# A change to a kernel

A Trainium2 kernel in Tile. Each change is traced through the code before it is run; then its result is given, and at the end why.

## The inputs

From the reference program:

~~~python
D_MODEL = 1024
BATCH = 1
SEQ = 256
DEPTH = 2
N_A = DEPTH // 2
N_B = DEPTH - N_A
D_FF = ((8 * D_MODEL // 3 + 127) // 128) * 128
FFN_RES_SCALE = 0.5
D_A = 2 * D_MODEL
CHUNK = 128
SGU_GROUPS = 8
SGU_GROUP_DIM = D_A // SGU_GROUPS
SB_HEADS = 16
SB_HEAD_DIM = D_MODEL // SB_HEADS
SB_KV_HEADS = 4
SB_GROUP = SB_HEADS // SB_KV_HEADS
Q_BLOCK = 128
NORM_EPS = 1e-6
LN_EPS = 1e-5
kernel_name = "yoco_gmlp_stickbreak_macaron"
_drawn_inputs = setup_inputs
def setup_inputs(seed: int = 0) -> dict:
    key = jax.random.key(seed)
    ks = jax.random.split(key, 20)
    f32 = jnp.float32
    nrm = lambda k, shape, fan_in: jax.random.normal(k, shape, f32) * (fan_in ** -0.5)
    gain = lambda k, shape: 1.0 + 0.02 * jax.random.normal(k, shape, f32)
    HD = SB_HEADS * SB_HEAD_DIM
    KVD = SB_KV_HEADS * SB_HEAD_DIM
    return {
        "x": jax.random.normal(ks[0], (BATCH, SEQ, D_MODEL), f32),
        "ffn_norm": gain(ks[1], (DEPTH, 2, D_MODEL)),
        "ffn_w_in": nrm(ks[2], (DEPTH, 2, D_MODEL, 2 * D_FF), D_MODEL),
        "ffn_w_out": nrm(ks[3], (DEPTH, 2, D_FF, D_MODEL), D_FF),
        "mix_norm": gain(ks[4], (DEPTH, D_MODEL)),
        "a_w_in": nrm(ks[5], (N_A, D_MODEL, 2 * D_A), D_MODEL),
        "a_ln_g": gain(ks[6], (N_A, D_A)),
        "a_ln_b": 0.02 * jax.random.normal(ks[7], (N_A, D_A), f32),
        "a_w_s": 0.5 * nrm(ks[8], (N_A, SGU_GROUPS, CHUNK, CHUNK), CHUNK),
        "a_b_s": gain(ks[9], (N_A, SGU_GROUPS, CHUNK)),
        "a_w_out": nrm(ks[10], (N_A, D_A, D_MODEL), D_A),
        "kv_norm": gain(ks[11], (D_MODEL,)),
        "w_kv": nrm(ks[12], (D_MODEL, 2 * KVD), D_MODEL),
        "b_w_q": nrm(ks[13], (N_B, D_MODEL, HD), D_MODEL),
        "b_w_o": nrm(ks[14], (N_B, HD, D_MODEL), HD),
        "final_norm": gain(ks[15], (D_MODEL,)),
    }
def setup_inputs(seed=0):
    import zlib
    import numpy as np
    out = dict(_drawn_inputs(seed))
    spreads = {}
    factors = {'ffn_norm': 3.791,
     'mix_norm': 4.031,
     'a_ln_g': 33.464,
     'a_ln_b': 32.377,
     'a_b_s': 5.034,
     'kv_norm': 21.57,
     'final_norm': 8.105}
    for name, (base, spread) in spreads.items():
        noise = np.random.default_rng([zlib.crc32(name.encode()), seed]).standard_normal(out[name].shape)
        drawn = base * np.exp(spread * noise) if base else spread * noise
        out[name] = __import__('jax').numpy.asarray(drawn.astype(out[name].dtype))
    for name, factor in factors.items():
        out[name] = (out[name] * factor).astype(out[name].dtype)
    return out
~~~

## The kernel

This version passes the check below.

~~~python
from contextlib import ExitStack
import concourse.bass as bass
import concourse.tile as tile
from concourse import mybir
from concourse.masks import make_identity
from concourse._compat import with_exitstack
F32 = mybir.dt.float32
F32R = mybir.dt.float32r
I32 = mybir.dt.int32
AF = mybir.ActivationFunctionType
ALU = mybir.AluOpType
PSUM = bass.MemoryType.PSUM
P = 128
T = 256
D = 1024
KC = D // P
DFF = 2816
NPAIR = DFF // 256
DA = 2048
UNIT = 1024
RMS_EPS = 1e-6
LN_EPS = 1e-5
RAW_AHEAD = 7
SPLIT_AHEAD = 5
WARM = 6, 10
ATT_STEPS = (
    "z0 p0 q2 z1 t0 z2 p1 v0 p2 t1 z3 v1 t2 q3 p3 z4 p4 y o0 z5 v2 "
    "t3 o1 p5 z6 v3 p6 t4 o2 z7 v4 t5 o3 p7 v5 t6 o4 v6 t7 o5 v7 o6 o7"
)
class Weights:
    def __init__(self, tc, raw_pool, hi_pool, lo_pool):
        self.nc = tc.nc
        self.keep_order = tc.keep_in_program_order
        self.strict = False
        self.behind = 0
        self.piece = UNIT
        self.pools = raw_pool, hi_pool, lo_pool
        self.sources = []
        self.raw = {}
        self.parts = {}
        self.loaded = 0
        self.split = 0
    def add(self, source):
        self.sources.append(source)
        return len(self.sources) - 1
    def order(self, ins):
        return self.keep_order(ins) if self.strict else ins
    def run_to(self, load, split):
        nc = self.nc
        while self.loaded < min(load, len(self.sources)):
            i = self.loaded
            raw = self.pools[0].tile([P, UNIT], F32, tag="raw", name=f"raw{i}")
            src = self.sources[i]
            view = raw if len(src.shape) == 2 else raw.rearrange("p (k c) -> p k c", k=src.shape[1])
            nc.sync.dma_start(view, src)
            self.raw[i] = raw
            self.loaded += 1
        while self.split < min(split, len(self.sources)):
            i = self.split
            raw = self.raw.pop(i)
            hi = self.pools[1].tile([P, UNIT], F32R, tag="whi", name=f"whi{i}")
            lo = self.pools[2].tile([P, UNIT], F32R, tag="wlo", name=f"wlo{i}")
            for c in range(0, UNIT, self.piece):
                cc = slice(c, c + self.piece)
                ins = nc.scalar.copy(hi[:, cc], raw[:, cc])
                self.order(ins)
                ins = nc.vector.tensor_sub(lo[:, cc], raw[:, cc], hi[:, cc].bitcast(F32))
                self.order(ins)
                if self.behind:
                    self.keep_order(ins)
                    self.behind -= 1
            self.parts[i] = hi, lo
            self.split += 1
    def get(self, i, inner):
        self.run_to(i + 1 + RAW_AHEAD, i + 1 + min(SPLIT_AHEAD, 2 + i // 2))
        hi, lo = self.parts.pop(i)
        if inner == UNIT:
            return hi, lo
        return tuple(t.rearrange("p (k c) -> p k c", c=inner) for t in (hi, lo))
@with_exitstack
def trunk(
    ctx: ExitStack,
    tc: tile.TileContext,
    x,
    ffn_norm,
    ffn_w_in,
    ffn_w_out,
    mix_norm,
    a_w_in,
    a_ln_g,
    a_ln_b,
    a_w_s,
    a_b_s,
    a_w_out,
    kv_norm,
    w_kv,
    b_w_q,
    b_w_o,
    final_norm,
    out,
):
    nc = tc.nc
    x = x[0]
    out = out[0]
    const = ctx.enter_context(tc.tile_pool(name="const", bufs=1))
    act = ctx.enter_context(tc.tile_pool(name="act", bufs=1))
    rawp = ctx.enter_context(tc.tile_pool(name="rawp", bufs=7))
    hip = ctx.enter_context(tc.tile_pool(name="hip", bufs=9))
    lop = ctx.enter_context(tc.tile_pool(name="lop", bufs=9))
    hp = ctx.enter_context(tc.tile_pool(name="hp", bufs=4))
    scr = ctx.enter_context(tc.tile_pool(name="scr", bufs=8))
    small = ctx.enter_context(tc.tile_pool(name="small", bufs=3))
    pg = ctx.enter_context(tc.tile_pool(name="pg", bufs=4, space=PSUM))
    py = ctx.enter_context(tc.tile_pool(name="py", bufs=4, space=PSUM))
    def gbank(name):
        return pg.tile([P, 512], F32, tag="pg", name=name)
    def ybank(name):
        return py.tile([P, 512], F32, tag="py", name=name)
    def scratch(name, width=512):
        return scr.tile([P, width], F32, tag="scr", name=name, padded_shape=[P, 516])
    def mm3(o, a, b, first, last):
        (ah, al), (bh, bl) = a, b
        nc.tensor.matmul(o, al, bh, start=first, stop=False, skip_group_check=True)
        nc.tensor.matmul(o, ah, bl, start=False, stop=False, skip_group_check=True)
        nc.tensor.matmul(o, ah, bh, start=False, stop=last, skip_group_check=True)
    def split(o_hi, o_lo, src):
        nc.scalar.copy(o_hi, src)
        nc.vector.tensor_sub(o_lo, src, o_hi.bitcast(F32))
    U_STEPS = [("in", 0), ("in", 1)]
    for j in range(2, 8):
        U_STEPS += [("in", j), ("mix", j - 2)]
        if j >= 3:
            U_STEPS += [("out", j - 3)]
    U_STEPS += [("mix", 6), ("out", 5), ("mix", 7), ("out", 6), ("out", 7)]
    W = Weights(tc, rawp, hip, lop)
    def cols(w, c0, kh):
        return w[kh * 512 : (kh + 1) * 512, c0 : c0 + 256].rearrange("(k p) c -> p k c", p=P)
    def rows(w, r0):
        return w[r0 : r0 + P, :]
    def plan_in_out(n, ins, w_out):
        steps = {}
        for j in range(n + 1):
            if j < n:
                steps["in", j] = [[W.add(cols(w, c0 + 256 * j, kh)) for w, c0 in ins] for kh in range(2)]
            if j:
                steps["out", j - 1] = [W.add(rows(w_out, 256 * (j - 1) + P * m)) for m in range(2)]
        return steps
    def plan_ffn(i, s):
        return plan_in_out(NPAIR, [(ffn_w_in[i, s], 0), (ffn_w_in[i, s], DFF)], ffn_w_out[i, s])
    plan00 = plan_ffn(0, 0)
    plan_v = [[W.add(cols(a_w_in[0], DA + 256 * j, kh)) for kh in range(2)] for j in range(8)]
    plan_u = {}
    for step in U_STEPS:
        kind, j = step
        if kind == "in":
            plan_u[step] = [W.add(cols(a_w_in[0], 256 * j, kh)) for kh in range(2)]
        elif kind == "out":
            plan_u[step] = [W.add(rows(a_w_out[0], 256 * j + P * m)) for m in range(2)]
    plan01 = plan_ffn(0, 1)
    plan_kv = [[W.add(cols(w_kv, 256 * j, kh)) for kh in range(2)] for j in range(2)]
    plan10 = plan_ffn(1, 0)
    plan_q = [[W.add(cols(b_w_q[0], 256 * j, kh)) for kh in range(2)] for j in range(4)]
    plan_o = [W.add(rows(b_w_o[0], P * b)) for b in range(8)]
    plan11 = plan_ffn(1, 1)
    xin = {}
    for hf in range(2):
        for tt in range(2):
            xin[tt, hf] = scratch(f"xin{tt}{hf}")
            nc.sync.dma_start(xin[tt, hf], x[tt * P : (tt + 1) * P, hf * 512 : (hf + 1) * 512])
        W.run_to(2 + 2 * hf, 0)
    ROWS = [[("ffn", ffn_norm.rearrange("a b (c p) -> (a b c) p", p=P))]]
    ROWS.append(
        [
            ("mix", mix_norm.rearrange("a (c p) -> (a c) p", p=P)),
            ("kv", kv_norm.rearrange("(c p) -> c p", p=P)),
            ("lng", a_ln_g.rearrange("a (c p) -> (a c) p", p=P)),
            ("lnb", a_ln_b.rearrange("a (c p) -> (a c) p", p=P)),
        ]
    )
    gT = [const.tile([P, sum(a.shape[0] for _, a in r)], F32, name=f"gT{i}") for i, r in enumerate(ROWS)]
    rowsb = [const.tile([t.shape[1], P], F32, name=f"rows{i}") for i, t in enumerate(gT)]
    gain_at = {}
    for i, group in enumerate(ROWS):
        r0 = 0
        for name, ap in group:
            n = ap.shape[0]
            gain_at[name] = gT[i], r0
            r0 += n
    def load_gains(i):
        for name, ap in ROWS[i]:
            r0 = gain_at[name][1]
            nc.scalar.dma_start(rowsb[i][r0 : r0 + ap.shape[0], :], ap)
    load_gains(0)
    ident = const.tile([P, P], F32, name="ident")
    make_identity(nc, ident)
    ones = const.tile([P, P], F32, name="ones")
    nc.vector.memset(ones, 1.0)
    table = const.tile([P, 1], F32, name="table")
    nc.scalar.activation(table, ones[:, :1], AF.Silu)
    def warm_up(n):
        bank = gbank("warm")
        for _ in range(n):
            W.order(nc.tensor.matmul(bank[:, :P], ones, ones, start=True, stop=True))
    def transpose_gains(i):
        n = gT[i].shape[1]
        pgain = gbank(f"pgain{i}")
        nc.tensor.transpose(pgain[:, :n], rowsb[i], ident[:n, :n])
        nc.vector.tensor_copy(gT[i], pgain[:, :n])
    def gain(name, i):
        t, c = gain_at[name]
        return t[:, c + i : c + i + 1]
    xT = act.tile([P, KC, T], F32, name="xT")
    xnh = act.tile([P, KC, T], F32R, name="xnh")
    xnl = act.tile([P, KC, T], F32R, name="xnl")
    acc = act.tile([P, T], F32, name="acc")
    rb = act.tile([P, T], F32, name="rb")
    rT = act.tile([P, 2], F32, name="rT")
    diag = act.tile([P, 2, P], F32, name="diag")
    def prepare(d, gains, sq=True):
        for (name, i), h, l in gains:
            g = gain(name, i * KC + d)
            W.order(nc.scalar.activation(h[:, d, :], xT[:, d, :], AF.Copy, scale=g))
            W.order(
                nc.vector.scalar_tensor_tensor(
                    l[:, d, :], xT[:, d, :], g, h[:, d, :].bitcast(F32), ALU.mult, ALU.subtract
                )
            )
        if sq:
            square(d)
    def square(d):
        if d == 0:
            nc.scalar.activation(acc, xT[:, d, :], AF.Square)
        else:
            s = scratch(f"sq{d}", T)
            nc.scalar.activation(s, xT[:, d, :], AF.Square)
            nc.gpsimd.tensor_add(acc, acc, s)
    eps = const.tile([P, 1], F32, name="eps")
    nc.vector.memset(eps, RMS_EPS)
    def newton(o, root, v, w):
        nc.vector.reciprocal(o, root)
        nc.vector.tensor_mul(w, o, o)
        nc.vector.scalar_tensor_tensor(w, w, -0.5, v, ALU.mult, ALU.mult)
        nc.vector.scalar_tensor_tensor(o, w, 1.5, o, ALU.add, ALU.mult)
    class Rms:
        def __init__(self, tag):
            self.tag = tag
        def columns(self):
            self.bank = ybank(f"pst{self.tag}")
            p = self.bank[:, T : T + 2]
            for tt in range(2):
                nc.tensor.matmul(
                    p[:, tt : tt + 1], acc[:, tt * P : (tt + 1) * P], ones[:, :1], start=True, stop=True
                )
            v = small.tile([P, 2], F32, tag="var", name=f"var{self.tag}")
            w = small.tile([P, 2], F32, tag="root", name=f"root{self.tag}")
            nc.scalar.activation(w, p, AF.Sqrt, scale=1.0 / D, bias=eps)
            tc.keep_in_program_order(nc.vector.tensor_scalar(v, p, 1.0 / D, RMS_EPS, ALU.mult, ALU.add))
            newton(rT, w, v, w)
            for tt in range(2):
                nc.vector.tensor_scalar_mul(diag[:, tt, :], ident, rT[:, tt : tt + 1])
            W.behind = 1
        def rows(self):
            nc.tensor.matmul(self.bank[:, :T], ones, diag, start=True, stop=True)
            nc.scalar.copy(rb, self.bank[:, :T])
            W.strict = False
    def load_x(hf):
        for d in range(hf * 4, hf * 4 + 4):
            ptr = ybank(f"ptr{d}")
            for tt in range(2):
                W.order(
                    nc.tensor.transpose(
                        ptr[:, tt * P : (tt + 1) * P], xin[tt, hf][:, (d % 4) * P : (d % 4 + 1) * P], ident
                    )
                )
            if d % 2:
                W.order(nc.vector.tensor_copy(xT[:, d, :], ptr[:, :T]))
            else:
                W.order(nc.scalar.copy(xT[:, d, :], ptr[:, :T]))
        for d in range(hf * 4, hf * 4 + 4):
            prepare(d, [(("ffn", 0), xnh, xnl)], False)
            if d % 2 == 0:
                s = scratch(f"sqx{d}", T) if d else acc
                nc.gpsimd.tensor_mul(s, xT[:, d, :], xT[:, d, :])
                if d:
                    nc.gpsimd.tensor_add(acc, acc, s)
            if d == 2:
                W.piece = 512
                W.run_to(0, 1)
                W.piece = UNIT
        W.run_to(0, 2)
        for d in range(hf * 4 + 1, hf * 4 + 4, 2):
            square(d)
    W.strict = True
    warm_up(WARM[0])
    transpose_gains(0)
    load_x(0)
    warm_up(WARM[1])
    def bc2(ap):
        return ap.unsqueeze(1).broadcast_to([P, 2, ap.shape[1]])
    def pair(ap):
        return ap.rearrange("p (m t) -> p m t", m=2)
    class Residual:
        def __init__(self, tag):
            self.banks = [ybank(f"y{tag}{i}") for i in range(4)]
        def at(self, d):
            return self.banks[d // 2][:, (d % 2) * T : (d % 2 + 1) * T]
        def add(self, w, h, first, last, ds=range(KC)):
            for d in ds:
                mm3(
                    self.at(d), tuple(t[:, d * P : (d + 1) * P] for t in w), h, first and d % 2 == 0, last
                )
    def close(y, tail, head, scale, gains):
        w, h = tail[0]
        y.add(w, h, False, False, range(head))
        for d in range(KC):
            for n, (w, h) in enumerate(tail):
                if n or d >= head:
                    y.add(w, h, False, n == len(tail) - 1, [d])
            nc.vector.scalar_tensor_tensor(
                xT[:, d, :], y.at(d), scale, xT[:, d, :], ALU.mult, ALU.add
            )
            prepare(d, gains)
    def project(outs, ids, xs, mid={}, by_bank=False):
        groups = []
        for kh in range(2):
            group = [(kh, b, i) for b, i in zip(outs, ids[kh])]
            groups += [[g] for g in group] if by_bank else [group]
        for n, group in enumerate(groups):
            ws = [(kh, b, W.get(i, 256)) for kh, b, i in group]
            for k4 in range(4):
                for kh, b, w in ws:
                    k = kh * 4 + k4
                    for m in range(2):
                        mm3(
                            b[:, m * T : (m + 1) * T],
                            tuple(t[:, k4, m * P : (m + 1) * P] for t in w),
                            tuple(t[:, k, :] for t in xs),
                            k == 0 and m == 0,
                            k == KC - 1,
                        )
            if n + 1 in mid:
                mid[n + 1]()
    def project_rows(o, ids, xs, mid={}):
        for kh in range(2):
            w = W.get(ids[kh], 256)
            for k4 in range(4):
                k = kh * 4 + k4
                for tt in range(2):
                    mm3(
                        o[:, tt * T : (tt + 1) * T],
                        tuple(t[:, k, tt * P : (tt + 1) * P] for t in xs),
                        tuple(t[:, k4, :] for t in w),
                        k == 0 and tt == 0,
                        k == KC - 1,
                    )
            if kh + 1 in mid:
                mid[kh + 1]()
    XN = (xnh, xnl)
    def ffn_in(tag, j, ids, mid={}, by_bank=False):
        banks = [gbank(f"g{tag}_{j}"), gbank(f"u{tag}_{j}")]
        project(banks, ids, XN, mid, by_bank)
        gs = scratch(f"gs{tag}_{j}")
        us = scratch(f"us{tag}_{j}")
        nc.vector.tensor_mul(pair(gs), pair(banks[0]), bc2(rb))
        nc.scalar.activation(gs, gs, AF.Silu)
        nc.vector.tensor_mul(pair(us), pair(banks[1]), bc2(rb))
        nc.vector.tensor_mul(us, us, gs)
        hh = hp.tile([P, 512], F32R, tag="hh", name=f"hh{tag}_{j}")
        hl = hp.tile([P, 512], F32R, tag="hl", name=f"hl{tag}_{j}")
        split(hh, hl, us)
        return hh, hl
    def chunk(h, m):
        return tuple(t[:, m * T : (m + 1) * T] for t in h)
    def ffn(tag, plan, gains, mid={}, by_bank=False, extra={}):
        hs = {0: ffn_in(tag, 0, plan["in", 0], mid, by_bank), 1: ffn_in(tag, 1, plan["in", 1])}
        y = Residual(tag)
        for j in range(NPAIR - 2):
            h = hs.pop(j)
            for m in range(2):
                y.add(W.get(plan["out", j][m], UNIT), chunk(h, m), j == 0 and m == 0, False)
            if j in extra:
                extra[j]()
            hs[j + 2] = ffn_in(tag, j + 2, plan["in", j + 2])
        tail = [
            (W.get(plan["out", j][m], UNIT), chunk(hs[j], m)) for j in (NPAIR - 2, NPAIR - 1) for m in range(2)
        ]
        y.add(*tail[0], False, False)
        close(y, tail[1:], 6, 0.5, gains)
    sgu = ExitStack()
    sg = sgu.enter_context(tc.tile_pool(name="sgu", bufs=1))
    wsT = sg.tile([P, 8, P], F32, name="wsT")
    bias = sg.tile([P, 16, P], F32, name="bias")
    wsbs = sg.tile([P, 2, UNIT], F32, tag="vsb", name="wsbs", padded_shape=[P, 2, DA])
    def load_spatial():
        load_gains(1)
        nc.sync.dma_start(
            wsbs[:, 0, :].rearrange("t (g s) -> t g s", g=8), a_w_s[0].rearrange("g t s -> t g s")
        )
        nc.sync.dma_start(
            wsbs[:, 1, :], a_b_s[0].rearrange("g t -> (g t)").unsqueeze(0).broadcast_to([P, UNIT])
        )
    ws3 = wsbs[:, 0, :].rearrange("t (g s) -> t g s", g=8)
    def spatial_weights(hf):
        gg = slice(hf * 4, hf * 4 + 4)
        nc.gpsimd.affine_select(
            ws3[:, gg],
            ws3[:, gg],
            pattern=[[0, 4], [-1, P]],
            compare_op=ALU.is_ge,
            fill=0.0,
            base=0,
            channel_multiplier=1,
        )
        pt = gbank(f"pws{hf}")
        for g in range(4):
            nc.tensor.transpose(pt[:, g * P : (g + 1) * P], ws3[:, hf * 4 + g, :], ident)
        nc.vector.tensor_copy(wsT[:, gg, :], pt.rearrange("s (g t) -> s g t", g=4))
    def spatial_bias(hf):
        pr = gbank(f"prs{hf}")
        nc.tensor.matmul(pr, ones, wsT[:, hf * 4 : hf * 4 + 4, :], start=True, stop=True)
        for c in range(hf * 8, hf * 8 + 8):
            g = c // 2
            nc.vector.scalar_tensor_tensor(
                bias[:, c, :],
                pr[:, (g % 4) * P : (g % 4 + 1) * P],
                gain("lnb", c),
                wsbs[:, 1, g * P : (g + 1) * P],
                ALU.mult,
                ALU.add,
            )
    norm = Rms("x")
    ffn(
        "a",
        plan00,
        [(("mix", 0), xnh, xnl)],
        {1: lambda: load_x(1), 3: norm.columns, 4: norm.rows},
        True,
        {
            0: load_spatial,
            2: lambda: transpose_gains(1),
            3: lambda: spatial_weights(0),
            4: lambda: spatial_weights(1),
            5: lambda: spatial_bias(0),
            6: lambda: spatial_bias(1),
        },
    )
    vsb = sg.tile([P, 2, DA], F32, tag="vsb", name="vsb")
    stats = small.tile([P, 2, 8, 6], F32, tag="bn", name="bn", bufs=1)
    def v_out(j, bank):
        for tt in range(2):
            o = vsb[:, tt, 256 * j : 256 * (j + 1)]
            nc.scalar.activation(
                o, bank[:, tt * T : (tt + 1) * T], AF.Gelu_apprx_tanh, scale=rT[:, tt : tt + 1]
            )
            nc.vector.bn_stats(stats[:, tt, j, :], o)
    first = [gbank(f"v{j}") for j in range(2)]
    norm = Rms("m0")
    project_rows(first[0], plan_v[0], XN, {2: norm.columns})
    project_rows(first[1], plan_v[1], XN, {2: norm.rows})
    for j in range(2):
        v_out(j, first[j])
    for j in range(2, 8):
        bank = gbank(f"v{j}")
        project_rows(bank, plan_v[j], XN)
        v_out(j, bank)
    mv = small.tile([P, 2, 2], F32, tag="mv", name="mv", bufs=1)
    for tt in range(2):
        nc.vector.bn_aggr(mv[:, tt, :], stats[:, tt, :, :])
    lv = small.tile([P, 2], F32, tag="var", name="lv")
    nc.vector.tensor_scalar_add(lv, mv[:, :, 1], LN_EPS)
    lr = small.tile([P, 2], F32, tag="lr", name="lr")
    lw = small.tile([P, 2], F32, tag="lw", name="lw")
    nc.scalar.activation(lw, lv, AF.Sqrt)
    newton(lr, lw, lv, lw)
    for hf in range(2):
        for tt in range(2):
            o = vsb[:, tt, hf * 1024 : (hf + 1) * 1024]
            nc.vector.tensor_scalar(o, o, mv[:, tt, 0:1], lr[:, tt : tt + 1], ALU.subtract, ALU.mult)
    def u_in(j):
        bank = gbank(f"uu{j}")
        project([bank], [[i] for i in plan_u["in", j]], XN)
        u = sg.tile([P, 512], F32, tag="u", name=f"usb{j}", bufs=4)
        nc.vector.tensor_mul(pair(u), pair(bank), bc2(rb))
        nc.scalar.activation(u, u, AF.Gelu_apprx_tanh)
        return u
    def mix(j, u):
        bank = gbank(f"mix{j}")
        s = scratch(f"mx{j}")
        for m in range(2):
            c = 2 * j + m
            for n in range(2):
                nc.tensor.matmul(
                    bank[:, m * T + n * P : m * T + (n + 1) * P],
                    vsb[:, n, c * P : (c + 1) * P],
                    wsT[:, j, :],
                    start=True,
                    stop=True,
                )
            nc.vector.scalar_tensor_tensor(
                s[:, m * T : (m + 1) * T].rearrange("p (n t) -> p n t", n=2),
                bank[:, m * T : (m + 1) * T].rearrange("p (n t) -> p n t", n=2),
                gain("lng", c),
                bc2(bias[:, c, :]),
                ALU.mult,
                ALU.add,
            )
        nc.vector.tensor_mul(s, s, u)
        hh = hp.tile([P, 512], F32R, tag="hh", name=f"hhs{j}")
        hl = hp.tile([P, 512], F32R, tag="hl", name=f"hls{j}")
        split(hh, hl, s)
        return hh, hl
    us = {}
    hs = {}
    y = Residual("s")
    tail = []
    for kind, j in U_STEPS:
        if kind == "in":
            us[j] = u_in(j)
        elif kind == "mix":
            hs[j] = mix(j, us.pop(j))
        else:
            h = hs.pop(j)
            for m in range(2):
                w = W.get(plan_u["out", j][m], UNIT)
                if (j, m) < (7, 0):
                    y.add(w, chunk(h, m), j == 0 and m == 0, False)
                else:
                    tail.append((w, chunk(h, m)))
    close(y, tail, 0, 1.0, [(("ffn", 1), xnh, xnl)])
    sgu.close()
    att = ExitStack()
    at = att.enter_context(tc.tile_pool(name="att", bufs=1))
    kz = [at.tile([P, 4, 2, T], F32R, name=f"kz{p}") for p in "hl"]
    vd = [at.tile([P, 2, 4, 2, 64], F32R, name=f"vd{p}") for p in "hl"]
    xkh = at.tile([P, KC, T], F32R, tag="bigh", name="xkh")
    xkl = at.tile([P, KC, T], F32R, tag="bigl", name="xkl")
    for t in kz:
        nc.gpsimd.memset(t.bitcast(F32), 0.0)
    norm = Rms("f1")
    ffn("b", plan01, [(("kv", 0), xkh, xkl), (("ffn", 2), xnh, xnl)], {1: norm.columns, 2: norm.rows})
    XK = (xkh, xkl)
    bank = gbank("kT")
    norm = Rms("f2")
    project([bank], [[i] for i in plan_kv[0]], XK, {2: norm.columns})
    vbank = gbank("v")
    project_rows(vbank, plan_kv[1], XK, {2: norm.rows})
    kf = scratch("kf")
    nc.vector.tensor_mul(pair(kf), pair(bank), bc2(rb))
    for r in range(2):
        rr = slice(r * 64, (r + 1) * 64)
        split(kz[0][rr, r::2, r, :], kz[1][rr, r::2, r, :], pair(kf)[rr])
        oo = slice((1 - r) * 64, (2 - r) * 64)
        for t in kz:
            nc.gpsimd.dma_start(t[oo, r::2, 1 - r, :].bitcast(F32), t[rr, r::2, r, :].bitcast(F32))
    vf = scratch("vf")
    for tt in range(2):
        nc.vector.tensor_scalar_mul(
            vf[:, tt * T : (tt + 1) * T], vbank[:, tt * T : (tt + 1) * T], rT[:, tt : tt + 1]
        )
        src = vf[:, tt * T : (tt + 1) * T].rearrange("p (h e) -> p h e", h=4)
        for r in range(2):
            split(vd[0][:, tt, :, r, :], vd[1][:, tt, :, r, :], src)
    ffn("c", plan10, [(("mix", 1), xnh, xnl)])
    rb8 = act.tile([P, T], F32, name="rb8")
    oT = [at.tile([P, KC, T], F32R, tag=f"big{p}", name=f"oT{p}") for p in "hl"]
    def q_out(j, bank):
        qf = scratch(f"qf{j}")
        nc.vector.tensor_mul(pair(qf), pair(bank), bc2(rb8))
        qh = hp.tile([P, 512], F32R, tag="hh", name=f"qh{j}")
        ql = hp.tile([P, 512], F32R, tag="hl", name=f"ql{j}")
        split(qh, ql, qf)
        return qh, ql
    def q_in(j):
        bank = ybank(f"q{j}")
        project([bank], [[i] for i in plan_q[j]], XN)
        return q_out(j, bank)
    def weights_of(b, q):
        kv = b // 2
        m = b % 2
        got = []
        for tt in range(2):
            S = P * (tt + 1)
            bank = gbank(f"z{b}_{tt}")
            z = bank[:, : 2 * S].rearrange("p (h s) -> p h s", h=2)
            mm3(
                z,
                tuple(t[:, m * T + tt * P : m * T + (tt + 1) * P] for t in q),
                tuple(t[:, kv, :, :S] for t in kz),
                True,
                True,
            )
            beta = scratch(f"beta{b}_{tt}", 2 * S).rearrange("p (h s) -> p h s", h=2)
            keep = scratch(f"keep{b}_{tt}", 2 * (S + 1)).rearrange("p (h s) -> p h s", h=2)
            nc.gpsimd.memset(keep[:, :, S : S + 1], 1.0)
            nc.scalar.activation(keep[:, :, :S], z, AF.Sigmoid, scale=-1.0)
            nc.scalar.activation(beta, z, AF.Sigmoid)
            got.append((beta, keep))
        for tt, (beta, keep) in enumerate(got):
            S = P * (tt + 1)
            for t, fill in ((keep, 1.0), (beta, 0.0)):
                dg = t[:, :, S - P : S]
                nc.gpsimd.affine_select(
                    dg, dg, pattern=[[0, 2], [-1, P]], compare_op=ALU.is_gt, fill=fill, base=0, channel_multiplier=1
                )
        return got
    def products_of(got):
        for tt, (beta, keep) in enumerate(got):
            S = P * (tt + 1)
            for h in range(2):
                rev = keep[:, h, :S][:, ::-1]
                nc.vector.tensor_tensor_scan(rev, rev, rev, 1.0, ALU.mult, ALU.bypass)
            (nc.vector if tt else nc.gpsimd).tensor_mul(beta, beta, keep[:, :, 1 : S + 1])
        return [beta for beta, _ in got]
    def transposed(b, a):
        t0 = gbank(f"at0_{b}")
        t1 = gbank(f"at1_{b}")
        for h in range(2):
            nc.tensor.transpose(t0[:, h * T : h * T + P], a[0][:, h, :], ident)
            nc.tensor.transpose(t0[:, h * T + P : (h + 1) * T], a[1][:, h, :P], ident)
            nc.tensor.transpose(t1[:, h * P : (h + 1) * P], a[1][:, h, P:], ident)
        a0 = [hp.tile([P, 512], F32R, tag=f"h{p}", name=f"a0{p}{b}") for p in "hl"]
        a1 = [hp.tile([P, T], F32R, tag=f"a1{p}", name=f"a1{p}{b}", bufs=2) for p in "hl"]
        split(a0[0], a0[1], t0)
        split(a1[0], a1[1], t1[:, :T])
        return a0, a1
    def values_of(b, a0, a1):
        kv = b // 2
        bank = gbank(f"o{b}")
        mm3(bank, tuple(t[:, 0, kv, :, :] for t in vd), tuple(a0), True, False)
        mm3(
            pair(bank)[:, :, P:],
            tuple(t[:, 1, kv, :, :] for t in vd),
            tuple(t.rearrange("p (h t) -> p h t", h=2) for t in a1),
            False,
            True,
        )
        for r in range(2):
            rr = slice(r * 64, (r + 1) * 64)
            split(oT[0][rr, b, :], oT[1][rr, b, :], bank[rr, r * T : (r + 1) * T])
    qs, es, aw, at2 = {}, {}, {}, {}
    norm = Rms("m1")
    first = [ybank(f"q{j}") for j in range(2)]
    project([first[0]], [[i] for i in plan_q[0]], XN, {2: norm.columns})
    project([first[1]], [[i] for i in plan_q[1]], XN, {1: norm.rows})
    nc.vector.tensor_scalar_mul(rb8, rb, 0.125)
    for j in range(2):
        qs[j] = q_out(j, first[j])
    y = None
    tail = []
    def att_step(kind, b):
        if kind == "q":
            qs[b] = q_in(b)
        elif kind == "z":
            es[b] = weights_of(b, qs[b // 2])
        elif kind == "p":
            aw[b] = products_of(es.pop(b))
        elif kind == "t":
            at2[b] = transposed(b, aw.pop(b))
        elif kind == "v":
            values_of(b, *at2.pop(b))
        elif kind == "o":
            w = W.get(plan_o[b], UNIT)
            h = (oT[0][:, b, :], oT[1][:, b, :])
            if b < 6:
                y.add(w, h, b == 0, False)
            else:
                tail.append((w, h))
    for step in ATT_STEPS.split():
        if step == "y":
            y = Residual("o")
        else:
            att_step(step[0], int(step[1]))
    close(y, tail, 0, 1.0, [(("ffn", 3), xnh, xnl)])
    att.close()
    fin = ctx.enter_context(tc.tile_pool(name="fin", bufs=1))
    gf = fin.tile([P, D], F32, name="gf")
    nc.sync.dma_start(gf, final_norm.unsqueeze(0).broadcast_to([P, D]))
    xo = fin.tile([P, 2, D], F32, name="xo")
    def back():
        for tt in range(2):
            for hf in range(2):
                bank = gbank(f"xb{tt}{hf}")
                for c in range(4):
                    nc.tensor.transpose(
                        bank[:, c * P : (c + 1) * P], xT[:, hf * 4 + c, tt * P : (tt + 1) * P], ident
                    )
                nc.scalar.copy(xo[:, tt, hf * 512 : (hf + 1) * 512], bank)
    norm = Rms("f3")
    hs = {0: ffn_in("d", 0, plan11["in", 0], {1: norm.columns, 2: norm.rows}), 1: ffn_in("d", 1, plan11["in", 1])}
    back()
    banks = [ybank(f"yo{i}") for i in range(4)]
    def out_add(w, h, first, last, tts):
        for tt in tts:
            for hf in range(2):
                mm3(
                    banks[tt * 2 + hf],
                    tuple(t[:, tt * P : (tt + 1) * P] for t in h),
                    tuple(t[:, hf * 512 : (hf + 1) * 512] for t in w),
                    first,
                    last,
                )
    for j in range(NPAIR - 2):
        h = hs.pop(j)
        for m in range(2):
            out_add(W.get(plan11["out", j][m], UNIT), chunk(h, m), j == 0 and m == 0, False, range(2))
        hs[j + 2] = ffn_in("d", j + 2, plan11["in", j + 2])
    tail = [
        (W.get(plan11["out", j][m], UNIT), chunk(hs[j], m)) for j in (NPAIR - 2, NPAIR - 1) for m in range(2)
    ]
    out_add(*tail[0], False, False, range(2))
    pieces = [slice(512, 768), slice(0, 512), slice(768, 1024)]
    for tt in range(2):
        ss = small.tile([P, 3], F32, tag="ss", name=f"ss{tt}")
        v = small.tile([P, 3], F32, tag="fv", name=f"fv{tt}")
        for i, cc in enumerate(pieces):
            bank = banks[tt * 2 + cc.start // 512][:, cc.start % 512 : cc.start % 512 + cc.stop - cc.start]
            for n, (w, h) in enumerate(tail[1:]):
                mm3(
                    bank,
                    tuple(t[:, tt * P : (tt + 1) * P] for t in h),
                    tuple(t[:, cc] for t in w),
                    False,
                    n == 2,
                )
            o = xo[:, tt, cc]
            nc.vector.scalar_tensor_tensor(o, bank, 0.5, o, ALU.mult, ALU.add)
            junk = scratch(f"junk{tt}{i}", cc.stop - cc.start)
            nc.scalar.activation(junk, o, AF.Square, accum_out=ss[:, i : i + 1])
            nc.gpsimd.tensor_mul(o, o, gf[:, cc])
            nc.vector.scalar_tensor_tensor(
                v[:, i : i + 1], ss[:, i : i + 1], 1.0 / D, v[:, i - 1 : i] if i else eps, ALU.mult, ALU.add
            )
        r = small.tile([P, 2], F32, tag="fr", name=f"fr{tt}")
        root = small.tile([P, 1], F32, tag="fw", name=f"fw{tt}")
        nc.scalar.activation(root, v[:, 2:3], AF.Sqrt)
        newton(r[:, 0:1], root, v[:, 2:3], r[:, 1:2])
        for i, cc in enumerate(pieces):
            o = xo[:, tt, cc]
            if i == 1:
                nc.vector.tensor_scalar_mul(o, o, r[:, 0:1])
            else:
                nc.scalar.mul(o, o, r[:, 0:1])
        for hf in range(2):
            cc = slice(hf * 512, (hf + 1) * 512)
            nc.sync.dma_start(out[tt * P : (tt + 1) * P, cc], xo[:, tt, cc])
_INS = ['x', 'ffn_norm', 'ffn_w_in', 'ffn_w_out', 'mix_norm', 'a_w_in', 'a_ln_g', 'a_ln_b', 'a_w_s',
        'a_b_s', 'a_w_out', 'kv_norm', 'w_kv', 'b_w_q', 'b_w_o', 'final_norm']
_OUTS = [((1, T, D), 'float32')]
def kernel(**inputs):
    import numpy as _np
    import concourse.bacc as _bacc
    import concourse.tile as _tile
    from concourse import mybir as _mybir
    from concourse.bass_utils import run_bass_kernel_spmd as _run
    nc = _bacc.Bacc("TRN2", target_bir_lowering=False, num_devices=1)
    arrays, args = {}, []
    for name in _INS:
        a = _np.ascontiguousarray(inputs[name])
        arrays[f"in_{name}_dram"] = a
        args.append(nc.dram_tensor(f"in_{name}_dram", a.shape, _mybir.dt.from_np(a.dtype), kind="ExternalInput").ap())
    for i, (shape, dtype) in enumerate(_OUTS):
        dt = _mybir.dt.from_np(_np.dtype(dtype))
        args.append(nc.dram_tensor(f"out_{i}_dram", shape, dt, kind="ExternalOutput").ap())
    with _tile.TileContext(nc) as tc:
        trunk(tc, *args)
    r = _run(nc, [arrays], core_ids=[0])
    got = tuple(r.results[0][f"out_{i}_dram"] for i in range(len(_OUTS)))
    return got[0]
~~~

## The check

Each version is built for the chip and then run in the instruction-level simulator with its race detector on. The run must end, and the outputs must be finite and agree with the reference within bounds. A version can fail by a data race, a semaphore race, a deadlock, NaN or inf, wrong values, a read of memory that it has not written, or a refusal by the build. The simulator fills memory that was never written with NaN and refuses most reads of bytes that still belong to an earlier tile. Tile gives a tile its slot at its first write; tiles of one tag take their slots in the order in which the code first writes them, while other ready work may be reordered; a deadlock over slots is found when the kernel is built.

## Change 1, to the kernel above

~~~diff
--- before.py
+++ after.py
@@ -20,8 +20,8 @@
 UNIT = 1024
 RMS_EPS = 1e-6
 LN_EPS = 1e-5
-RAW_AHEAD = 7
-SPLIT_AHEAD = 5
+RAW_AHEAD = 5
+SPLIT_AHEAD = 4
 WARM = 6, 10
 ATT_STEPS = (
     "z0 p0 q2 z1 t0 z2 p1 v0 p2 t1 z3 v1 t2 q3 p3 z4 p4 y o0 z5 v2 "
@@ -104,18 +104,20 @@
     out = out[0]
     const = ctx.enter_context(tc.tile_pool(name="const", bufs=1))
     act = ctx.enter_context(tc.tile_pool(name="act", bufs=1))
-    rawp = ctx.enter_context(tc.tile_pool(name="rawp", bufs=7))
-    hip = ctx.enter_context(tc.tile_pool(name="hip", bufs=9))
-    lop = ctx.enter_context(tc.tile_pool(name="lop", bufs=9))
-    hp = ctx.enter_context(tc.tile_pool(name="hp", bufs=4))
-    scr = ctx.enter_context(tc.tile_pool(name="scr", bufs=8))
+    rawp = ctx.enter_context(tc.tile_pool(name="rawp", bufs=5))
+    hip = ctx.enter_context(tc.tile_pool(name="hip", bufs=7))
+    lop = ctx.enter_context(tc.tile_pool(name="lop", bufs=7))
+    scr = ctx.enter_context(tc.tile_pool(name="scr", bufs=5))
     small = ctx.enter_context(tc.tile_pool(name="small", bufs=3))
-    pg = ctx.enter_context(tc.tile_pool(name="pg", bufs=4, space=PSUM))
-    py = ctx.enter_context(tc.tile_pool(name="py", bufs=4, space=PSUM))
+    psum = ExitStack()
+    hp = psum.enter_context(tc.tile_pool(name="hp", bufs=4))
+    pg = psum.enter_context(tc.tile_pool(name="pg", bufs=4, space=PSUM))
+    py = psum.enter_context(tc.tile_pool(name="py", bufs=4, space=PSUM))
+    pools = {"g": pg, "y": py}
     def gbank(name):
-        return pg.tile([P, 512], F32, tag="pg", name=name)
+        return pools["g"].tile([P, 512], F32, tag="pg", name=name)
     def ybank(name):
-        return py.tile([P, 512], F32, tag="py", name=name)
+        return pools["y"].tile([P, 512], F32, tag="py", name=name)
     def scratch(name, width=512):
         return scr.tile([P, width], F32, tag="scr", name=name, padded_shape=[P, 516])
     def mm3(o, a, b, first, last):
@@ -161,7 +163,9 @@
     plan10 = plan_ffn(1, 0)
     plan_q = [[W.add(cols(b_w_q[0], 256 * j, kh)) for kh in range(2)] for j in range(4)]
     plan_o = [W.add(rows(b_w_o[0], P * b)) for b in range(8)]
-    plan11 = plan_ffn(1, 1)
+    plan11 = [
+        [[W.add(cols(ffn_w_in[1, 1], c0 + 256 * j, kh)) for c0 in (0, DFF)] for kh in range(2)] for j in range(NPAIR)
+    ]
     xin = {}
     for hf in range(2):
         for tt in range(2):
@@ -672,77 +676,201 @@
             att_step(step[0], int(step[1]))
     close(y, tail, 0, 1.0, [(("ffn", 3), xnh, xnl)])
     att.close()
+    psum.close()
+    pools["g"] = ctx.enter_context(tc.tile_pool(name="pi", bufs=1, space=PSUM))
+    pools["y"] = ctx.enter_context(tc.tile_pool(name="pq", bufs=7, space=PSUM))
     fin = ctx.enter_context(tc.tile_pool(name="fin", bufs=1))
+    fm = ctx.enter_context(tc.tile_pool(name="fm", bufs=2))
     gf = fin.tile([P, D], F32, name="gf")
     nc.sync.dma_start(gf, final_norm.unsqueeze(0).broadcast_to([P, D]))
     xo = fin.tile([P, 2, D], F32, name="xo")
+    class Forms:
+        def __init__(self, w):
+            self.w = w
+            self.raw = {}
+            self.parts = {}
+        def block(self, j, m, n):
+            r = 256 * j + P * m
+            return self.w[r : r + P, n * 512 : (n + 1) * 512]
+        def load(self, j):
+            t = fm.tile([P, 3, 512], F32, tag="raw", name=f"fraw{j}")
+            for s, (m, n) in enumerate(((1, 1), (0, 0), (1, 0))):
+                nc.sync.dma_start(t[:, s, :], self.block(j, m, n))
+            self.raw[j] = t
+        def split(self, j, step, s0, s1):
+            t = self.raw[j]
+            n = s1 - s0
+            h = fm.tile([P, n, 512], F32R, tag=f"h{step}", bufs=1 + (step < 2), name=f"fh{step}_{j}")
+            l = fm.tile([P, n, 512], F32R, tag=f"l{step}", bufs=1 + (step < 2), name=f"fl{step}_{j}")
+            nc.scalar.copy(h, t[:, s0:s1, :])
+            nc.vector.tensor_sub(l, t[:, s0:s1, :], h.bitcast(F32))
+            return [(h[:, i, :], l[:, i, :]) for i in range(n)]
+        def first(self, j):
+            p = self.parts[j] = {}
+            p["B22"], p["B11"], p["B21"] = self.split(j, 0, 0, 3)
+            nc.gpsimd.dma_start(
+                self.raw[j][:, 0:2, :],
+                self.block(j, 0, 1).unsqueeze(1).broadcast_to([P, 2, 512]),
+                accum_op=ALU.add,
+            )
+        def second(self, j):
+            p = self.parts[j]
+            p["R3"], p["R1"] = self.split(j, 1, 0, 2)
+            t = self.raw[j]
+            nc.gpsimd.dma_start(t[:, 1, :], self.block(j, 1, 1), accum_op=ALU.add)
+            nc.gpsimd.dma_start(t[:, 2, :], t[:, 1, :], accum_op=ALU.add)
+        def third(self, j):
+            p = self.parts[j]
+            p["R2"], p["R4"] = self.split(j, 2, 1, 3)
+            del self.raw[j]
+    SLOT = {"A11": 0, "A22": 1, "A12": 2, "S1": 3, "S2": 4, "S3": 5, "S4": 6}
+    PRODUCTS = {
+        1: ("A11", "B11"),
+        2: ("A12", "B21"),
+        3: ("S4", "B22"),
+        4: ("A22", "R4"),
+        5: ("S1", "R1"),
+        6: ("S2", "R2"),
+        7: ("S3", "R3"),
+    }
+    forms = Forms(ffn_w_out[1, 1])
+    wd = {}
+    fs = {}
+    def in_half(j, m, bank):
+        for kh in range(2):
+            if m == 0:
+                wd[kh] = [W.get(i, 256) for i in plan11[j][kh]]
+            for k4 in range(4):
+                k = kh * 4 + k4
+                for n, w in enumerate(wd[kh]):
+                    mm3(
+                        bank[:, n * T : (n + 1) * T],
+                        tuple(t[:, k4, m * P : (m + 1) * P] for t in w),
+                        (xnh[:, k, :], xnl[:, k, :]),
+                        k == 0 and n == 0,
+                        k == KC - 1,
+                    )
+        if m == 0:
+            fs[j] = fm.tile([P, 8, P], F32, tag="fs", name=f"fs{j}", bufs=1)
+        gu = scratch(f"gud{j}_{m}")
+        nc.vector.tensor_mul(pair(gu), pair(bank), bc2(rb))
+        nc.scalar.activation(gu[:, :T], gu[:, :T], AF.Silu)
+        nc.vector.tensor_mul(fs[j][:, 2 * m : 2 * m + 2, :], pair(gu[:, :T]), pair(gu[:, T:]))
+        if m:
+            f = fs.pop(j)
+            nc.vector.tensor_sub(f[:, 4, :], f[:, 2, :], f[:, 0, :])
+            nc.vector.tensor_add(f[:, 5, :], f[:, 4, :], f[:, 1, :])
+            nc.vector.tensor_sub(f[:, 6, :], f[:, 0, :], f[:, 1, :])
+            nc.vector.tensor_sub(f[:, 7, :], f[:, 3, :], f[:, 5, :])
+            h = fm.tile([P, 7, P], F32R, tag="fsh", name=f"fsh{j}")
+            l = fm.tile([P, 7, P], F32R, tag="fsl", name=f"fsl{j}")
+            split(h, l, f[:, 1:, :])
+            fs[j] = h, l
     def back():
         for tt in range(2):
             for hf in range(2):
-                bank = gbank(f"xb{tt}{hf}")
+                bank = ybank(f"xb{tt}{hf}")
                 for c in range(4):
                     nc.tensor.transpose(
                         bank[:, c * P : (c + 1) * P], xT[:, hf * 4 + c, tt * P : (tt + 1) * P], ident
                     )
                 nc.scalar.copy(xo[:, tt, hf * 512 : (hf + 1) * 512], bank)
+    q = {}
+    def out_add(j, which, last=False, cc=slice(0, 512)):
+        for n in which:
+            a, b = PRODUCTS[n]
+            s = SLOT[a]
+            mm3(
+                q[n][:, cc],
+                tuple(t[:, s, :] for t in fs[j]),
+                tuple(t[:, cc] for t in forms.parts[j][b]),
+                j == 0,
+                last,
+            )
     norm = Rms("f3")
-    hs = {0: ffn_in("d", 0, plan11["in", 0], {1: norm.columns, 2: norm.rows}), 1: ffn_in("d", 1, plan11["in", 1])}
+    forms.load(0)
+    in_half(0, 0, gbank("i0_0"))
+    norm.columns()
+    norm.rows()
+    forms.first(0)
+    forms.load(1)
+    in_half(0, 1, ybank("i0_1"))
     back()
-    banks = [ybank(f"yo{i}") for i in range(4)]
-    def out_add(w, h, first, last, tts):
-        for tt in tts:
-            for hf in range(2):
-                mm3(
-                    banks[tt * 2 + hf],
-                    tuple(t[:, tt * P : (tt + 1) * P] for t in h),
-                    tuple(t[:, hf * 512 : (hf + 1) * 512] for t in w),
-                    first,
-                    last,
-                )
-    for j in range(NPAIR - 2):
-        h = hs.pop(j)
-        for m in range(2):
-            out_add(W.get(plan11["out", j][m], UNIT), chunk(h, m), j == 0 and m == 0, False, range(2))
-        hs[j + 2] = ffn_in("d", j + 2, plan11["in", j + 2])
-    tail = [
-        (W.get(plan11["out", j][m], UNIT), chunk(hs[j], m)) for j in (NPAIR - 2, NPAIR - 1) for m in range(2)
-    ]
-    out_add(*tail[0], False, False, range(2))
-    pieces = [slice(512, 768), slice(0, 512), slice(768, 1024)]
-    for tt in range(2):
-        ss = small.tile([P, 3], F32, tag="ss", name=f"ss{tt}")
-        v = small.tile([P, 3], F32, tag="fv", name=f"fv{tt}")
-        for i, cc in enumerate(pieces):
-            bank = banks[tt * 2 + cc.start // 512][:, cc.start % 512 : cc.start % 512 + cc.stop - cc.start]
-            for n, (w, h) in enumerate(tail[1:]):
-                mm3(
-                    bank,
-                    tuple(t[:, tt * P : (tt + 1) * P] for t in h),
-                    tuple(t[:, cc] for t in w),
-                    False,
-                    n == 2,
-                )
-            o = xo[:, tt, cc]
-            nc.vector.scalar_tensor_tensor(o, bank, 0.5, o, ALU.mult, ALU.add)
-            junk = scratch(f"junk{tt}{i}", cc.stop - cc.start)
-            nc.scalar.activation(junk, o, AF.Square, accum_out=ss[:, i : i + 1])
-            nc.gpsimd.tensor_mul(o, o, gf[:, cc])
-            nc.vector.scalar_tensor_tensor(
-                v[:, i : i + 1], ss[:, i : i + 1], 1.0 / D, v[:, i - 1 : i] if i else eps, ALU.mult, ALU.add
-            )
+    forms.second(0)
+    for j in range(1, NPAIR):
+        in_half(j, 0, gbank(f"i{j}_0"))
+        forms.first(j)
+        forms.third(j - 1)
+        if j == 1:
+            q = {n: ybank(f"q{n}") for n in range(1, 8)}
+        if j + 1 < NPAIR:
+            forms.load(j + 1)
+        out_add(j - 1, (1, 2, 3, 5))
+        in_half(j, 1, gbank(f"i{j}_1"))
+        forms.second(j)
+        if j + 1 < NPAIR:
+            out_add(j - 1, (7, 6, 4))
+    forms.third(NPAIR - 1)
+    def at(tt, n):
+        return xo[:, tt, n * 512 : (n + 1) * 512]
+    def add(o, a, scale, b):
+        nc.vector.scalar_tensor_tensor(o, a, scale, b, ALU.mult, ALU.add)
+    ss = {tt: small.tile([P, 4], F32, tag="ss", name=f"ss{tt}") for tt in range(2)}
+    def square(tt, i, cc):
+        junk = scratch(f"junk{tt}{i}", cc.stop - cc.start)
+        o = xo[:, tt, cc]
+        nc.scalar.activation(junk, o, AF.Square, accum_out=ss[tt][:, i : i + 1])
+        nc.gpsimd.tensor_mul(o, o, gf[:, cc])
+    def finish(tt, n):
+        v = small.tile([P, 1], F32, tag="fv", name=f"fv{tt}")
         r = small.tile([P, 2], F32, tag="fr", name=f"fr{tt}")
         root = small.tile([P, 1], F32, tag="fw", name=f"fw{tt}")
-        nc.scalar.activation(root, v[:, 2:3], AF.Sqrt)
-        newton(r[:, 0:1], root, v[:, 2:3], r[:, 1:2])
-        for i, cc in enumerate(pieces):
-            o = xo[:, tt, cc]
-            if i == 1:
-                nc.vector.tensor_scalar_mul(o, o, r[:, 0:1])
-            else:
-                nc.scalar.mul(o, o, r[:, 0:1])
-        for hf in range(2):
-            cc = slice(hf * 512, (hf + 1) * 512)
-            nc.sync.dma_start(out[tt * P : (tt + 1) * P, cc], xo[:, tt, cc])
+        nc.vector.reduce_sum(v, ss[tt][:, :n], axis=mybir.AxisListType.X)
+        nc.vector.tensor_scalar(v, v, 1.0 / D, RMS_EPS, ALU.mult, ALU.add)
+        nc.scalar.activation(root, v, AF.Sqrt)
+        newton(r[:, 0:1], root, v, r[:, 1:2])
+        nc.vector.tensor_scalar_mul(at(tt, 0), at(tt, 0), r[:, 0:1])
+        nc.scalar.mul(at(tt, 1), at(tt, 1), r[:, 0:1])
+        for h in range(2):
+            nc.sync.dma_start(out[tt * P : (tt + 1) * P, h * 512 : (h + 1) * 512], at(tt, h))
+    def rest(n, cc=slice(0, 512)):
+        if n in (7, 6, 4):
+            out_add(NPAIR - 2, (n,), False, cc)
+        out_add(NPAIR - 1, (n,), True, cc)
+    t1 = scratch("t1")
+    t5 = scratch("t5")
+    t6 = scratch("t6")
+    t7 = scratch("t7")
+    rest(1)
+    nc.scalar.mul(t1, q[1], 0.5)
+    rest(6)
+    nc.vector.tensor_add(at(1, 0), at(1, 0), t1)
+    nc.vector.scalar_tensor_tensor(
+        t6, q[6], 0.5, t1, ALU.mult, ALU.subtract
+    )
+    rest(5)
+    nc.vector.tensor_add(at(1, 1), at(1, 1), t6)
+    nc.scalar.mul(t5, q[5], 0.5)
+    rest(2)
+    add(at(1, 0), q[2], 0.5, at(1, 0))
+    square(1, 0, slice(0, 512))
+    nc.vector.tensor_sub(at(1, 1), at(1, 1), t5)
+    rest(3)
+    add(at(1, 1), q[3], 0.5, at(1, 1))
+    square(1, 1, slice(512, 1024))
+    rest(7)
+    add(t7, q[7], 0.5, t6)
+    nc.vector.tensor_add(at(0, 1), at(0, 1), t7)
+    nc.vector.tensor_sub(at(0, 1), at(0, 1), t5)
+    square(0, 0, slice(512, 1024))
+    nc.vector.tensor_sub(at(0, 0), at(0, 0), t7)
+    finish(1, 2)
+    for i in range(2):
+        cc = slice(i * 256, (i + 1) * 256)
+        rest(4, cc)
+        add(xo[:, 0, cc], q[4][:, cc], 0.5, xo[:, 0, cc])
+        square(0, 1 + i, cc)
+    finish(0, 3)
 _INS = ['x', 'ffn_norm', 'ffn_w_in', 'ffn_w_out', 'mix_norm', 'a_w_in', 'a_ln_g', 'a_ln_b', 'a_w_s',
         'a_b_s', 'a_w_out', 'kv_norm', 'w_kv', 'b_w_q', 'b_w_o', 'final_norm']
 _OUTS = [((1, T, D), 'float32')]
~~~

### Trace

**Step 1, the hunks.**
- Constants: `RAW_AHEAD` 5, `SPLIT_AHEAD` 4.
- Pools: rawp 5, hip and lop 7, scr 5. hp, pg and py move into an ExitStack `psum`, and banks now come through `pools`.
- `plan11`: only the input weights remain, ordered `[j][kh][c0]`.
- Tail: `psum.close()`, then pi (1 bank), pq (7 banks), fin and fm.
- `Forms`: tags raw, h0/l0, h1/l1, h2/l2, with accumulating gpsimd DMAs.
- `in_half`: tags fs, fsh, fsl. `out_add` works over seven products in banks q1..q7.
- Main loop over j, then `rest`, `square`, `finish` and the final combination.

**Step 2, SBUF bytes in the tail.** rawp 20480, hip and lop 57344, scr 5·2080 = 10400, const 2464, act 28704 (rb8 included), small 8·96 + 416 = 1184. These make 120576. fm: raw 12288, h0/l0 24576, h1/l1 16384, h2/l2 8192, fs 4096, fsh/fsl 14336, in all 79872. fin is 12288. The total is 212736, against 224 KiB less the 16 KiB scratch, about 212,800. It fits by less than 100 bytes. The old attention phase sums to 28672+73728+16640+2464+28704+1184+20480+40960 = 212832, and that was built, so the sum holds. PSUM is 1+7 = 8 banks.

**Step 3, the algebra.** In `fs`, slots 0..3 are A11, A21, A12, A22 (token half, K half). The code forms f4 = A12−A11, f5 = f4+A21, f6 = A11−A21, f7 = A22−f5. `f[:, 1:, :]` drops slot 0, so the name "A11" is really A21, "A12" is A22 and "A22" is A12. Raw slots hold B22, B11, B21. After `first`, slots 0 and 1 are B22+B12 (R3) and B11+B12 (R1). After `second`, slot 1 is B11+B12+B22 (R2) and slot 2 is the sum of all four (R4).
- at(1,0): q1+q2 = A21·B11 + A22·B21, right.
- at(1,1): q6−q1−q5+q3 = A21·B12 + A22·B22, right.
- at(0,1): q7+q6−q1−q5 = A11·B12 + A12·B22, right.
- at(0,0): q4−(q7+q6−q1) = A11·B11 + A12·B21, right.

All carry 0.5. Wrong values do not come from here.

**Step 4, the accumulating DMAs.** They are issued from gpsimd, as the Trainium skill's DMA page requires for accumulate. The broadcast repeats only its source; the destination names each element once. `t[:, 2, :]` reads `t[:, 1, :]` after an accumulate into it, an overlap on a tile that Tile orders by semaphore. R1 and R3 are read before slot 1 changes, a WAR on the same tile.

**Step 5, weight slots with 7 buffers.** `get(i)` splits through index i+4. In `in_half(j, 0)` four weights i0..i0+3 are taken and kept for m=1, and the last get splits i0+7, the eighth tile. Does it block? Its slot is that of i0, released by matmuls of `in_half(j, 1)`, which read only i0..i0+3, xn and a free bank. The scheduler can place them first. `W.behind` touches only the split of i0+8, and for j=0 the second half uses a ybank and does not need rb to run its matmuls. The four-weight tail in `ffn` is the same: `y.add(*tail[0]...)` frees i0 independently. Raw loads always need a raw tile already split. No cycle.

**Step 6, scratch with 5 slots in attention.** z4 finds beta3_0 and beta3_1 live; keep4_0, beta4_0 and keep4_1 fill the five. beta4_1 waits, but `products_of` for tt=0 needs nothing of tt=1 and frees keep4_0. z5 then gets keep5_0, and the next slot needs t3. Banks z5_0 and z5_1 are held, o2 drains, and at0_3 and at1_3 take the remaining two. t3 runs and frees beta3. z6 against t4 and z7 against t5 go alike. Tight, yet each wait has an independent release.

**Step 7, names.** `square` and `at` are redefined only after the last `prepare` and after `att.close()`. `split` inside `in_half` is the three-argument function.

**Step 8, lifetimes in `Forms`.** The tags are made with `bufs=1 + (step < 2)`: h0, l0, h1, l1 have 2 and h2, l2 have 1.
- j=1: `third(0)` writes fh2_0, then `out_add(0, (7, 6, 4))` is its last reader. At j=2 `third(1)` follows that reader. Fine.
- j=9: `third(8)` writes fh2_8, `out_add(8, (7, 6, 4))` reads it. Fine.
- j=10: `third(9)` writes fh2_9. `if j + 1 < NPAIR` is false, so products 6 and 4 of block 9 are not issued. Then `forms.third(NPAIR - 1)` creates fh2_10 on the single slot.

So fh2_10 cannot be written until every reader of fh2_9 is done. Among those readers are `out_add(NPAIR - 2, (n,), False, cc)` for n=6 and for n=4, the latter once per cc.

**Step 9, can those readers all go first?** For n=6 yes: out_add(9,6) needs fh2_9 and q6 but nothing of fh2_10. For n=4 the loop gives:
- i=0: out_add(9,4, 0:256), which reads fh2_9; out_add(10,4, 0:256), which reads R4 of fh2_10; then `add(xo[:, 0, cc], q[4][:, cc], ...)` on Vector reading q4.
- i=1: out_add(9,4, 256:512), which reads fh2_9 again.

The columns are disjoint; does that free the i=1 matmul? q4 is one 2 KiB bank. Tile serializes two engines on one bank of a tensor, so the i=1 matmuls follow the Vector read, which follows out_add(10,4, 0:256). TensorE pairs in that bank also keep queue order. The Trainium skill's PSUM page explains why a bank may not be read by Vector while TensorE writes other columns of it.

The chain closes: fh2_10's first write waits for release of fh2_9; that waits for out_add(9,4, 256:512); that waits for the read of q4's first half; that waits for out_add(10,4, 0:256); that needs fh2_10. fl2 has the same ring.

**Step 10, the other double-lived tiles at the end.** fsh/fsl 9 and 10, and h1/l1 9 and 10, have two slots each. t1, t5, t6, t7 and a junk tile fit in five. Only h2/l2 are short.

**Step 11, weighing.** Arithmetic, space and the earlier slot waits close. The one-slot tags h2 and l2 with block 9's product 4 split in two column pieces form a cycle on every schedule that respects bank order. The forecast is a slot deadlock found while the kernel is built. The remaining doubt is whether bank ordering really ties disjoint column pieces.

Verdict before the run: it deadlocks (chance of passing: 14 in 100).

### Result

The version deadlocked.

~~~text
DeadlockException: Deadlock detected!
Tile fh2_10_11708 (needed by I-11710, InstTensorCopy from kernel.py::705) is waiting for a slot of tag 'h2' of pool 'fm' (bufs=1); all of that tag's slots are held by fh2_9_11625.
If the tiles on a line above must be live at the same time, raise bufs= for their tag or give some of them another tag.
  line 892, in kernel: with _tile.TileContext(nc) as tc:
~~~

## Trying a fix

Steps 8 and 9 found this fault: fh2_10 waits on tag h2 (bufs=1) of pool fm, held by fh2_9, whose column-split product 4 closes the ring. A repair must issue block 9's products 7, 6 and 4 whole before forms.third(NPAIR - 1).

~~~diff
--- before.py
+++ after.py
@@ -809,6 +809,5 @@
         in_half(j, 1, gbank(f"i{j}_1"))
         forms.second(j)
-        if j + 1 < NPAIR:
-            out_add(j - 1, (7, 6, 4))
+        out_add(j - 1, (7, 6, 4))
     forms.third(NPAIR - 1)
     def at(tt, n):
@@ -835,6 +834,4 @@
             nc.sync.dma_start(out[tt * P : (tt + 1) * P, h * 512 : (h + 1) * 512], at(tt, h))
     def rest(n, cc=slice(0, 512)):
-        if n in (7, 6, 4):
-            out_add(NPAIR - 2, (n,), False, cc)
         out_add(NPAIR - 1, (n,), True, cc)
     t1 = scratch("t1")
~~~

Every reader of fh2_9 and fl2_9 now precedes the write of fh2_10 and needs only q7, q6, q4 and block 9's forms, so the single slots come free. Each product still gets its eleven blocks once. No tile is added, and the SBUF total stays less than 100 bytes under the limit. The doubt is a second fault, hidden so far, in the accumulating DMAs or in numerical agreement. Chance of passing: 86 in 100.

The patched version passed the check.

The run confirms that the build's deadlock is gone and the outputs agree; nothing was run on a chip. The patch cures the fault and gives up postponing block 9's products 7, 6 and 4. "must issue block 9's products 7, 6 and 4" is too strong: product 7 reads R3 under `h1`, so by the same reasoning moving 6 and 4 would do, though that was not run. "needs only q7, q6, q4 and block 9's forms" leaves out `fs[9]`, which those products also read and which does not depend on `fh2_10`.

## Why change 1 failed

The rules are that a tile keeps its slot until its accesses finish, of which the message shows only that fh2_9 holds the single slot, and Tile's bank-level ordering within a tile, which rests on the code's use of q4 and on the Trainium skill's Tile page; the PSUM page on collisions gives only the hardware's reason for it. The first read of q4 also needs `at(0, 0)` less t7, hence q6 with block 10. Before the change the output weights rotated through nine slots of `whi` and `wlo`, and the tail held only a few of them.

On a chip. The build stops while the instructions are being ordered, so no program exists and nothing reaches a chip.

The trace in hindsight. The forecast was right. Steps 8 and 9 decided it and hold. Recounting gives the same 212736 bytes in the tail and 212832 in the attention phase of the kernel before the change, and the algebra of step 3 comes out as written. Step 9 left out that the first q4 read also waits for t7, and so for q6 with block 10; that lengthens the ring but still passes through the q4 read. Step 11's doubt is settled only in that a deadlock exists, since the message does not say which link held. The patched version keeps the five scratch slots of step 6 and the seven weight slots of step 5, and it passed, so neither makes the build deadlock, as both steps said.

To carry over. When a software-pipelined loop skips its trailing consumers on the last trip, list which tiles of the last two blocks are live together, tag by tag, and compare with `bufs`. Where a tag has more such tiles than slots, check whether any reader of the old tile waits, directly or through other work, on the new tile: only then is it a deadlock. A consumer cut into column pieces of one PSUM bank with reads between is one way to make such a wait.
